# A change to a kernel

A Trainium2 kernel in Tile. Each change is traced through the code before it is run; then its result is given, and at the end why.

## The inputs

From the reference program:

~~~python
D_MODEL = 1024
BATCH = 1
SEQ = 512
DEPTH = 1
GDN_HEADS = 8
GDN_DK = 128
GDN_DV = 128
SSD_HEADS = 16
SSD_HEADDIM = 64
SSD_GROUPS = 2
SSD_STATE = 128
CONV_K = 4
CHUNK = 64
D_FF = 2816
FFN_CONV_K = 3
EPS = 1e-6
GDN_QK = GDN_HEADS * GDN_DK
GDN_V = GDN_HEADS * GDN_DV
SSD_D = SSD_HEADS * SSD_HEADDIM
SSD_BC = SSD_GROUPS * SSD_STATE
SSD_HPG = SSD_HEADS // SSD_GROUPS
MIX_WIDTH = GDN_V + SSD_D
GDN_CONV_CH = 2 * GDN_QK + GDN_V
SSD_CONV_CH = SSD_D + 2 * SSD_BC
IN_SPLITS = (GDN_QK, GDN_QK, GDN_V, GDN_V, GDN_HEADS, GDN_HEADS,
             SSD_D, SSD_D, SSD_BC, SSD_BC, SSD_HEADS)
D_IN_PROJ = sum(IN_SPLITS)
DEPTH_2 = 2
Q_BLOCK = 128
NORM_EPS = 1e-6
SB_HEADS = 8
SB_HEAD_DIM = 64
SB_WIDTH = SB_HEADS * SB_HEAD_DIM
POOL_WINDOWS = (2, 4, 8, 16)
POOL_GROUPS = len(POOL_WINDOWS)
POOL_WIDTH = D_MODEL - SB_WIDTH
POOL_GROUP_DIM = POOL_WIDTH // POOL_GROUPS
EVEN_IN_WIDTH = 3 * SB_WIDTH + POOL_WIDTH
EVEN_MIX_WIDTH = SB_WIDTH + POOL_WIDTH
GLA_HEADS = 4
def setup_inputs(seed=0):
    out = dict(first_inputs(seed))
    for name, value in second_inputs(seed + 1).items():
        if name != "x":
            out[name + "_2"] = value
    return out
def setup_inputs(seed=0):
    import zlib
    import numpy as np
    out = dict(_drawn_inputs(seed))
    spreads = {}
    factors = {'ffn_conv_b': 2.775,
     'mix_norm_even_2': 5.283,
     'sb_q_gain_2': 8.0,
     'sb_k_gain_2': 8.0,
     'mix_norm_odd_2': 4.386,
     'gla_b_a_2': 26.933,
     'gla_o_gain_2': 23.639,
     'ffn_norm_2': 4.37,
     'ffn_conv_b_2': 8.0}
    for name, (base, spread) in spreads.items():
        noise = np.random.default_rng([zlib.crc32(name.encode()), seed]).standard_normal(out[name].shape)
        drawn = base * np.exp(spread * noise) if base else spread * noise
        out[name] = __import__('jax').numpy.asarray(drawn.astype(out[name].dtype))
    for name, factor in factors.items():
        out[name] = (out[name] * factor).astype(out[name].dtype)
    return out
~~~

## The kernel

This version passes the check below.

~~~python
from contextlib import ExitStack
import numpy as np
import concourse.bass as bass
from concourse import mybir
from concourse._compat import with_exitstack
F32 = mybir.dt.float32
F32R = mybir.dt.float32r
I32 = mybir.dt.int32
AF = mybir.ActivationFunctionType
ALU = mybir.AluOpType
PSUM = bass.MemoryType.PSUM
DRAM = bass.MemoryType.DRAM
P = 128
S = 512
D = 1024
KB = D // P
NT = S // P
EPS = 1e-6
GDN_H = 8
SSD_H = 16
FF = 2816
FB = FF // P
PV = [
    ("pre_mix", 8), ("post_mix", 8), ("pre_ffn", 8), ("post_ffn", 8),
    ("gdn_cw", 24 * 4), ("ssd_cw", 12 * 4), ("ssd_cb", 12), ("gdn_nw", 1), ("ssd_nw", 8),
    ("f0_cw", 44 * 3), ("f0_cb", 44),
    ("mix_even", 8), ("sbq", 1), ("sbk", 1), ("pool_scale", 4),
    ("mix_odd", 8), ("gla_g", 2),
    ("ffn1", 8), ("f1_cw", 44 * 3), ("f1_cb", 44),
    ("ffn2", 8), ("f2_cw", 44 * 3), ("f2_cb", 44),
]
PVO = {}
_o = 0
for _n, _c in PV:
    PVO[_n] = _o
    _o += _c
NPV = _o
CST = [("ident", 128), ("tri", 128), ("ones", 128), ("lev", 2 * 64), ("b16", 8), ("i16", 16),
       ("vis", 128), ("later", 128), ("blk64", 128), ("suf64", 128), ("ind64", 2), ("cnt", 64)]
CSO = {}
_o = 0
for _n, _c in CST:
    CSO[_n] = (_o, _c)
    _o += _c
NCST = _o
def make_consts():
    i = np.arange(P)
    c = {}
    c["ident"] = np.eye(P)
    c["tri"] = (i[:, None] <= i[None, :])
    c["ones"] = np.ones((P, P))
    lev = []
    for l in range(4, 6):
        b = 1 << l
        left = i[(i // b) % 2 == 0]
        lev.append(((i[:, None] // (2 * b)) == (left[None, :] // (2 * b))) & (((i[:, None] // b) % 2) == 1))
    c["lev"] = np.concatenate(lev, axis=1)
    c["b16"] = (i[:, None] // 16 == np.arange(8)[None, :])
    c["i16"] = (i[:, None] % 16 == np.arange(16)[None, :])
    c["vis"] = (i[:, None] < i[None, :])
    c["later"] = (i[:, None] > i[None, :])
    c["blk64"] = (i[:, None] // 64 == i[None, :] // 64) / 64.0
    c["suf64"] = (i[:, None] > i[None, :]) & (i[:, None] // 64 == i[None, :] // 64)
    c["ind64"] = (i[:, None] // 64 == np.arange(2)[None, :])
    cnt = np.ones((4, 16))
    for g, w in enumerate((2, 4, 8, 16)):
        for t in range(w):
            cnt[g, t] = w / (t + 1.0)
    c["cnt"] = np.broadcast_to(cnt.reshape(1, 64), (P, 64))
    return np.ascontiguousarray(np.concatenate([np.asarray(c[n], np.float64) for n, _ in CST], axis=1).astype(np.float32))
class Prog:
    def __init__(s, ctx, tc, a):
        s.tc, s.nc, s.a = tc, tc.nc, a
        s.cp = ctx.enter_context(tc.tile_pool(name="cp", bufs=1))
        s.sb = ctx.enter_context(tc.tile_pool(name="sb", bufs=1))
        s.pp = ctx.enter_context(tc.tile_pool(name="pp", bufs=3, space=PSUM))
        s.pm = ctx.enter_context(tc.tile_pool(name="pm", bufs=5, space=PSUM))
        s.dr = ctx.enter_context(tc.tile_pool(name="dr", bufs=1, space=DRAM))
        s.n = 0
        s.phn = 0
        s.pre = []
        nc = s.nc
        s.cst = s.cp.tile([P, NCST], F32, name="cst")
        s.pv = s.cp.tile([P, NPV], F32, name="pv")
        nc.scalar.dma_start(s.pv, a["pv"])
        nc.gpsimd.dma_start(s.cst, a["cst"])
        s.laterR = s.cp.tile([P, P], F32R, name="laterR")
        nc.vector.tensor_copy(s.laterR, s.c("later"))
        s.onesR = s.cp.tile([P, P], F32R, name="onesR")
        nc.vector.tensor_copy(s.onesR, s.c("ones"))
        s.epsc = s.cp.tile([P, 1], F32, name="epsc")
        nc.vector.memset(s.epsc, EPS)
    def nm(s, p):
        s.n += 1
        return f"{p}{s.n}"
    def c(s, name):
        o, w = CSO[name]
        return s.cst[:, o:o + w]
    def p(s, name, i=0):
        o = PVO[name] + i
        return s.pv[:, o:o + 1]
    def phase(s, **bufs):
        s.nb = bufs
        s.phn += 1
        return s.tc.tile_pool(name=f"ph{s.phn}", bufs=1, reuse_waits="tile")
    def t(s, dt=F32, tag="t", role="t", w=S):
        return s.ph.tile([P, w], dt, tag=tag, bufs=s.nb[tag], name=s.nm(role + "_"))
    def act(s, dt=F32R):
        return s.sb.tile([P, S], dt, tag="act", bufs=NBUF["act"], name=s.nm("a"))
    def x8(s):
        return s.sb.tile([P, 4, S], F32, tag="x8", bufs=2, name=s.nm("x"))
    def small(s, w, tag=None, bufs=2):
        return s.ph.tile([P, w], F32, tag=tag or f"s{w}", bufs=bufs, name=s.nm("s"))
    def ps(s):
        return s.pp.tile([P, S], F32, tag="pp", bufs=3, name=s.nm("pp"))
    def pt(s, role="pm"):
        return s.pm.tile([P, S], F32, tag="pm", bufs=5, name=s.nm(role + "_"))
    def rsqrt(s, x, w, tag):
        v = s.nc.vector
        y = s.small(w, tag=tag + "y")
        t = s.small(w, tag=f"rs{w}")
        yi, xi = y.bitcast(I32), x.bitcast(I32)
        v.tensor_scalar(yi, xi, 1, None, ALU.logical_shift_right)
        v.tensor_scalar(yi, yi, -1, 0x5F3759DF, ALU.mult, ALU.add)
        for _ in range(3):
            v.tensor_mul(t, y, y)
            v.scalar_tensor_tensor(t, t, -0.5, x, ALU.mult, ALU.mult)
            v.scalar_tensor_tensor(y, t, 1.5, y, ALU.add, ALU.mult)
        return y
    def wload(s, src, f):
        nc = s.nc
        raw = s.sb.tile([P, 1024], F32, tag="wr", bufs=NBUF["wr"], name=s.nm("wr"))
        nc.sync.dma_start(raw[:, :f], src)
        hi = s.sb.tile([P, 1024], F32R, tag="wh", bufs=NBUF["wh"], name=s.nm("wh"))
        lo = s.sb.tile([P, 1024], F32R, tag="wl", bufs=NBUF["wl"], name=s.nm("wl"))
        nc.scalar.copy(hi[:, :f], raw[:, :f])
        nc.vector.tensor_sub(lo[:, :f], raw[:, :f], hi[:, :f])
        return hi, lo
    def prefetch(s, src):
        s.pre.append(s.wload(src[0], src[1] * P))
    def mm3(s, out, l, r, first, last):
        mm = s.nc.tensor.matmul
        mm(out, l[0], r[0], start=first, stop=False)
        mm(out, l[0], r[1], start=False, stop=False)
        mm(out, l[1], r[0], start=False, stop=last)
    def proj_fm(s, srcs, acts):
        ws = [(s.pre.pop(0) if s.pre else s.wload(ap, n * P), n) for ap, n in srcs]
        out = s.ps()
        k, tot = 0, len(acts)
        for (hi, lo), n in ws:
            for i in range(n):
                c = slice(i * P, (i + 1) * P)
                s.mm3(out, (hi[:, c], lo[:, c]), acts[k], k == 0, k == tot - 1)
                k += 1
        assert k == tot
        return out
    def proj_tm(s, srcs, acts, evac):
        ws = [s.wload(ap, 1024) for ap in srcs]
        for tb in range(NT):
            out = s.ps()
            tc_ = slice(tb * P, (tb + 1) * P)
            for k in range(KB):
                hi, lo = ws[k // 4]
                c = slice((k % 4) * 256, (k % 4) * 256 + 256)
                ah, al = acts[k]
                s.mm3(out[:, :256], (ah[:, tc_], al[:, tc_]), (hi[:, c], lo[:, c]), k == 0, k == KB - 1)
            evac(tb, out[:, :256])
    def split(s, src, scale):
        nc = s.nc
        hi, lo = s.act(), s.act()
        nc.scalar.activation(hi, src, AF.Copy, scale=scale)
        nc.vector.scalar_tensor_tensor(lo, src, scale, hi, ALU.mult, ALU.subtract)
        return hi, lo
    def split1(s, src, al=None, pool=False):
        nc = s.nc
        al = al or s.act
        hi, lo = al(), al()
        nc.scalar.copy(hi, src)
        (nc.gpsimd if pool else nc.vector).tensor_tensor(lo, src, hi, ALU.subtract)
        return hi, lo
    def prep_h(s, xs, gain, first=False):
        nc = s.nc
        acts = []
        acc = s.t(tag="u")
        for k, x in enumerate(xs):
            acts.append(s.split(x, s.p(gain, k)))
            sq = acc if k == 0 else s.t(tag="u")
            if first:
                nc.gpsimd.tensor_tensor(sq, x, x, ALU.mult)
            else:
                nc.scalar.activation(sq, x, AF.Square)
            if k:
                nc.vector.tensor_add(acc, acc, sq)
        return acts, acc
    def stats(s, acc):
        nc = s.nc
        ps = s.pt("st")
        for tb in range(NT):
            nc.tensor.matmul(ps[:, tb:tb + 1], acc[:, tb * P:(tb + 1) * P], s.c("ones")[:, 0:1], start=True, stop=True)
        m = s.small(NT, tag="stm")
        nc.vector.tensor_scalar(m, ps[:, :NT], 1.0 / D, EPS, ALU.mult, ALU.add)
        R = s.rsqrt(m, NT, "st")
        return R, s.bcast(R)
    def bcast(s, R):
        nc = s.nc
        dg = s.t(tag="u")
        nc.vector.tensor_tensor(dg.rearrange("p (a b) -> p a b", a=NT),
                                s.c("ident").unsqueeze(1).to_broadcast([P, NT, P]),
                                R.unsqueeze(2).to_broadcast([P, NT, P]), ALU.mult)
        pb = s.pt("bc")
        nc.tensor.matmul(pb, s.c("ones"), dg, start=True, stop=True)
        rb = s.sb.tile([P, S], F32, tag="rb", bufs=2, name=s.nm("rb"))
        nc.scalar.copy(rb, pb)
        return rb
    def scaled(s, ps, rb, tag="u"):
        u = s.t(tag=tag, role="u")
        s.nc.vector.tensor_tensor(u, ps, rb, ALU.mult)
        return u
    def conv(s, u, w, taps, bias=None, out=None):
        nc = s.nc
        c = out if out is not None else s.t(tag="u", role="c")
        if bias is None:
            nc.scalar.activation(c, u, AF.Copy, scale=w(taps - 1))
        else:
            nc.scalar.activation(c, u, AF.Identity, scale=w(taps - 1), bias=bias)
        for j in range(taps - 2, -1, -1):
            sh = taps - 1 - j
            nc.vector.scalar_tensor_tensor(c[:, sh:], u[:, :S - sh], w(j), c[:, sh:], ALU.mult, ALU.add)
        return c
    def ffn(s, X, gain, wu, wd, cw, cb):
        nc = s.nc
        acts, acc = s.prep_h(X, gain)
        R, rb = s.stats(acc)
        G = []
        def galloc():
            galloc.n += 1
            return s.act() if galloc.n <= NBUF["act"] - 16 else s.t(F32R, tag="g")
        galloc.n = 0
        for j in range(FB):
            cc = []
            for m in (j, FB + j):
                ps = s.proj_fm([(wu[m], KB)], acts)
                u = s.scaled(ps, rb)
                cc.append(s.conv(u, lambda t, m=m: s.p(cw, m * 3 + t), 3, bias=s.p(cb, m)))
            g, u = cc
            nc.scalar.activation(g, g, AF.Silu)
            nc.vector.tensor_mul(u, u, g)
            G.append(s.split1(u, galloc))
        for m in range(KB):
            ps = s.proj_fm([(wd[m][:, 0:1024], 8), (wd[m][:, 1024:1920], 7), (wd[m][:, 1920:2816], 7)], G)
            yield m, ps
    def add_res(s, X, gen):
        for m, ps in gen:
            s.nc.vector.tensor_add(X[m], X[m], ps)
        return X
    def post_norm(s, gen, gain, X, alloc, part=None):
        nc = s.nc
        acc = s.t(tag="u")
        F = []
        for m, ps in gen:
            if part is None:
                f = alloc()
                nc.scalar.copy(f, ps)
                fs = ps
            else:
                f = fs = part[m]
                nc.vector.tensor_add(f, f, ps)
            F.append(f)
            if m == 0:
                nc.scalar.activation(acc, fs, AF.Square)
            else:
                sq = s.t(tag="u")
                nc.scalar.activation(sq, fs, AF.Square)
                nc.vector.tensor_add(acc, acc, sq)
        R, rb = s.stats(acc)
        for m in range(KB):
            f = F[m]
            nc.vector.scalar_tensor_tensor(f, f, s.p(gain, m), rb, ALU.mult, ALU.mult)
            nc.vector.tensor_add(X[m], X[m], f)
        return X
    def new_x(s):
        a, b = s.x8(), s.x8()
        return [a[:, i, :] for i in range(4)] + [b[:, i, :] for i in range(4)]
    def load_x(s, X):
        for k in range(KB):
            s.nc.scalar.dma_start(X[k], s.a["x_t"][k])
    def mix1(s):
        nc, a = s.nc, s.a
        v, sc, te = nc.vector, nc.scalar, nc.tensor
        xs = [s.t() for _ in range(KB)]
        for k in range(KB):
            nc.sync.dma_start(xs[k], a["x_t"][k])
            if k % 4 == 0:
                s.prefetch((a["w_sm"][0], KB) if k == 0 else (a["w_qkvz"][0], KB))
        acts, acc = s.prep_h(xs, "pre_mix", first=True)
        R, rb = s.stats(acc)
        rv = s.cp.tile([P, 64], F32, name="rv")
        sc.dma_start(rv, a["rv"])
        ident = s.c("ident")
        tri_b = s.c("tri").unsqueeze(1).to_broadcast([P, NT, P])
        def v3(t, n=NT):
            return t.rearrange("p (a b) -> p a b", a=n)
        psm = s.proj_fm([(a["w_sm"][0], KB)], acts)
        usm = s.t()
        v.tensor_tensor(usm[0:32, :], psm[0:32, :], rb[0:32, :], ALU.mult)
        pst = s.pt("pst")
        for tb in range(NT):
            te.transpose(pst[:, tb * 32:(tb + 1) * 32], usm[0:32, tb * P:(tb + 1) * P], ident[0:32, 0:32])
        sp = s.small(128, tag="sp", bufs=1)
        sp3 = v3(sp)
        v.tensor_copy(sp, pst[:, 0:128])
        beta = s.small(32, tag="beta", bufs=1)
        beta3 = v3(beta)
        sc.activation(beta3, sp3[:, :, 0:8], AF.Exp, scale=-1.0)
        v.tensor_scalar(beta, beta, 1.0, None, ALU.add)
        v.reciprocal(beta, beta)
        yd = s.small(96, tag="yd", bufs=1)
        yd3 = v3(yd)
        v.tensor_tensor(yd3, sp3[:, :, 8:32], rv[:, 24:48].unsqueeze(1).to_broadcast([P, NT, 24]), ALU.add)
        ya = s.small(96, tag="ya", bufs=1)
        sc.activation(ya, yd, AF.Abs)
        sc.activation(ya, ya, AF.Exp, scale=-1.0)
        sc.activation(ya, ya, AF.Ln, bias=s.c("ones")[:, 0:1])
        dt = s.small(96, tag="dt", bufs=1)
        v.scalar_tensor_tensor(dt, yd, 0.0, ya, ALU.max, ALU.add)
        dt3 = v3(dt)
        na = s.small(24, tag="na", bufs=1)
        sc.activation(na, rv[:, 0:24], AF.Exp)
        g = s.small(96, tag="g", bufs=1)
        g3 = v3(g)
        v.scalar_tensor_tensor(g3, dt3, -1.0, na.unsqueeze(1).to_broadcast([P, NT, 24]), ALU.mult, ALU.mult)
        pgc = s.pt("pgc")
        te.matmul(pgc[:, 0:96], s.c("tri"), g, start=True, stop=True)
        te.matmul(pgc[:, 96:192], s.c("ones"), g, start=True, stop=True)
        gc = s.small(192, tag="gc", bufs=1)
        v.tensor_copy(gc, pgc[:, 0:192])
        dec = s.small(96, tag="dec", bufs=1)
        v.tensor_sub(dec, gc[:, 96:192], gc[:, 0:96])
        sc.activation(dec, dec, AF.Exp)
        eg = s.small(192, tag="eg", bufs=1)
        sc.activation(eg, gc, AF.Exp)
        neg = s.small(96, tag="neg", bufs=1)
        v.tensor_scalar(neg, eg[:, 0:96], -1.0, None, ALU.mult)
        gc3, dec3, egc3, egl3, neg3 = v3(gc[:, 0:96]), v3(dec), v3(eg[:, 0:96]), v3(eg[:, 96:192]), v3(neg)
        pgt = s.pt("pgt")
        for c in range(NT):
            te.matmul(pgt[0:24, c * P:(c + 1) * P], g3[:, c, :], s.c("tri"), start=True, stop=True)
        gct = s.t()
        v.tensor_copy(gct[0:24, :], pgt[0:24, :])
        gcd = s.dr.tile([24, S], F32, name="gcd")
        sc.dma_start(gcd, gct[0:24, :])
        def grow(h):
            r = s.t()
            nc.gpsimd.dma_start(r, gcd[h:h + 1, :].to_broadcast([P, S]))
            return r
        def decay(r, h):
            for c in range(NT):
                v.tensor_scalar(r[:, c * P:(c + 1) * P], r[:, c * P:(c + 1) * P], gc3[:, c, h:h + 1], 0.0, ALU.subtract, ALU.min)
            sc.activation(r, r, AF.Exp)
            return r
        def qkv_proj(m):
            ps = s.proj_fm([(a["w_qkvz"][m], KB)], acts)
            u = s.scaled(ps, rb)
            c = s.conv(u, lambda j: s.p("gdn_cw", m * 4 + j), 4, out=s.t(tag="q", role="qkv"))
            sc.activation(c, c, AF.Silu)
            return c
        def to_tok(f):
            ps = s.pt("ps")
            for c in range(NT):
                te.transpose(ps[:, c * P:(c + 1) * P], f[:, c * P:(c + 1) * P], ident)
            return v3(ps)
        levels = [s.c("lev")[:, l * 64:(l + 1) * 64] for l in range(2)]
        b16, i16 = s.c("b16"), s.c("i16")
        def left(t, b):
            return t.rearrange("p (m two b) -> p m two b", two=2, b=b)[:, :, 0, :]
        def sumsq(f, out, col):
            pk = to_tok(f)
            for c in range(NT):
                j = s.small(P, tag="r", bufs=3)
                sc.activation(j, pk[:, c, :], AF.Square, accum_out=out[:, col + c:col + c + 1])
            return pk
        def gdn(h, qf, kf, vf):
            ss = s.small(8, tag="ss", bufs=3)
            ptk = sumsq(kf, ss, 0)
            kd = s.t()
            v.tensor_tensor(v3(kd), ptk, dec3[:, :, h].unsqueeze(2).to_broadcast([P, NT, P]), ALU.mult)
            sumsq(qf, ss, 4)
            v.tensor_scalar(ss, ss, EPS, None, ALU.add)
            w2 = s.small(4, tag="w2", bufs=3)
            v.reciprocal(w2, ss[:, 0:4])
            v.tensor_mul(w2, w2, beta3[:, :, h])
            yield
            DT = grow(h)
            qe = s.t()
            sc.activation(qe, DT, AF.Exp)
            decay(DT, h)
            pg = s.pt("pg")
            for c in range(NT):
                cs = slice(c * P, (c + 1) * P)
                te.matmul(pg[:, cs], kf[:, cs], kf[:, cs], start=True, stop=True)
            B = s.t()
            for c in range(NT):
                cs = slice(c * P, (c + 1) * P)
                v.scalar_tensor_tensor(B[:, cs], pg[:, cs], w2[:, c:c + 1], DT[:, cs], ALU.mult, ALU.mult)
            E = s.t()
            E4 = E.rearrange("p (c m i) -> p c m i", c=NT, i=16)
            v.tensor_tensor(E4, B.rearrange("p (c m i) -> p c m i", c=NT, i=16),
                            b16.unsqueeze(1).unsqueeze(3).to_broadcast([P, NT, 8, 16]), ALU.mult)
            bd = s.small(64, tag="bd", bufs=3)
            v.tensor_reduce(v3(bd), E.rearrange("p (c m i) -> p c i m", c=NT, i=16), mybir.AxisListType.X, ALU.add)
            bdd = s.dr.tile([P, 64], F32, tag="bdd", bufs=4, name=s.nm("bdd"))
            nc.sync.dma_start(bdd, bd)
            AR = [s.act(F32), s.act(F32)]
            for z in range(2):
                nc.sync.dma_start(AR[z], bdd.rearrange("(m j) c -> m (j c)", m=8)[:, z * S:(z + 1) * S].unsqueeze(1).to_broadcast([8, 16, S]))
            yield
            pq = s.pt("pqk")
            for c in range(NT):
                cs = slice(c * P, (c + 1) * P)
                te.matmul(pq[:, cs], kf[:, cs], qf[:, cs], start=True, stop=True)
            v.tensor_mul(DT, pq, DT)
            nc.gpsimd.tensor_tensor(v3(DT), v3(DT), tri_b, ALU.mult)
            PT = DT
            v.tensor_mul(qe, qe, qf)
            rk = s.rsqrt(ss[:, 0:4], 4, "rk")
            nk = s.small(4, tag="nk", bufs=3)
            v.tensor_mul(nk, rk, ss[:, 0:4])
            eo = s.small(4, tag="eo", bufs=3)
            v.tensor_scalar(eo, ss[:, 4:8], float(P) * EPS, None, ALU.mult)
            nkv = s.t()
            v.tensor_tensor(v3(nkv), to_tok(vf), nk.unsqueeze(2).to_broadcast([P, NT, P]), ALU.mult)
            yield
            A4 = [t_.rearrange("p (j c i) -> p j c i", j=8, c=NT) for t_ in AR]
            Yc = s.small(64, tag="Yc", bufs=3)
            Y3 = v3(Yc)
            v.tensor_copy(Y3, i16.unsqueeze(1).to_broadcast([P, NT, 16]))
            tmp = s.small(64, tag="tmp", bufs=3)
            t3 = v3(tmp)
            for k in range(15):
                v.tensor_tensor(t3[:, :, k + 1:], A4[k // 8][:, k % 8, :, k + 1:], Y3[:, :, k:k + 1].to_broadcast([P, NT, 15 - k]), ALU.mult)
                v.tensor_sub(Y3[:, :, k + 1:], Y3[:, :, k + 1:], t3[:, :, k + 1:])
                if k % 4 == 3:
                    yield
            X, Y = s.t(), s.t()
            v.tensor_tensor(Y.rearrange("p (c m i) -> p c m i", c=NT, i=16),
                            Y3.unsqueeze(2).to_broadcast([P, NT, 8, 16]),
                            b16.unsqueeze(1).unsqueeze(3).to_broadcast([P, NT, 8, 16]), ALU.mult)
            def transp(dst, src, role):
                pY = s.pt(role)
                for c in range(NT):
                    te.transpose(pY[:, c * P:(c + 1) * P], src[:, c * P:(c + 1) * P], ident)
                sc.copy(dst, pY)
            transp(X, Y, "pX")
            yield
            for l, b in enumerate((16, 32)):
                pT = s.pt("pT")
                for c in range(NT):
                    cs = slice(c * P, (c + 1) * P)
                    te.matmul(pT[:, c * 64:(c + 1) * 64], B[:, cs], left(X[:, cs], b), start=True, stop=True)
                T = s.ph.tile([P, 256], F32, tag="T", bufs=3, name=s.nm("T"))
                v.tensor_tensor(v3(T), v3(pT[:, 0:256]), levels[l].unsqueeze(1).to_broadcast([P, NT, 64]), ALU.mult)
                pU = s.pt("pU")
                for c in range(NT):
                    te.matmul(pU[:, c * 64:(c + 1) * 64], Y[:, c * P:(c + 1) * P], T[:, c * 64:(c + 1) * 64], start=True, stop=True)
                Xl = left(X, b)
                v.tensor_sub(Xl, Xl, pU[:, 0:256].rearrange("p (m b) -> p m b", b=b))
                transp(Y, X, "pY")
                yield
            pT = s.pt("pT")
            for c in range(NT):
                te.matmul(pT[64:128, c * 64:(c + 1) * 64], B[0:64, c * P + 64:(c + 1) * P], X[0:64, c * P:c * P + 64], start=True, stop=True)
            T = s.ph.tile([P, 256], F32, tag="T", bufs=3, name=s.nm("T"))
            sc.copy(T[64:128, :], pT[64:128, 0:256])
            pU = s.pt("pU")
            for c in range(NT):
                te.matmul(pU[0:64, c * 64:(c + 1) * 64], T[64:128, c * 64:(c + 1) * 64], Y[64:128, c * P + 64:(c + 1) * P], start=True, stop=True)
            v.tensor_scalar(v3(Y)[0:64, :, 64:128], v3(pU[0:64, 0:256]), -1.0, None, ALU.mult)
            yield
            o = s.t()
            so = s.small(4, tag="so", bufs=3)
            st = None
            for c in range(NT):
                cs = slice(c * P, (c + 1) * P)
                if c == 0:
                    r = nkv[:, cs]
                else:
                    pk = s.pt("pk")
                    te.matmul(pk[:, :P], kf[:, cs], st, start=True, stop=True)
                    r = s.small(P, tag="r", bufs=3)
                    v.scalar_tensor_tensor(r, pk[:, :P], neg3[:, c, h:h + 1], nkv[:, cs], ALU.mult, ALU.add)
                pu = s.pt("pu")
                te.matmul(pu[:, :P], Y[:, cs], r, start=True, stop=True)
                vt = s.small(P, tag="vt", bufs=3)
                v.tensor_scalar(vt, pu[:, :P], w2[:, c:c + 1], None, ALU.mult)
                old = st
                if c < NT - 1:
                    pS = s.pt("pS")
                    te.matmul(pS[:, :P], kd[:, cs], vt, start=True, stop=True)
                    st = s.small(P, tag="st", bufs=4)
                    if c == 0:
                        v.tensor_copy(st, pS[:, :P])
                    else:
                        v.scalar_tensor_tensor(st, old, egl3[:, c, h:h + 1], pS[:, :P], ALU.mult, ALU.add)
                po = s.pt("po")
                if c > 0:
                    te.matmul(po[:, :P], qe[:, cs], old, start=True, stop=False)
                te.matmul(po[:, :P], PT[:, cs], vt, start=(c == 0), stop=True)
                v.tensor_copy(o[:, cs], po[:, :P])
                sq = s.small(P, tag="r", bufs=3)
                sc.activation(sq, o[:, cs], AF.Square, accum_out=so[:, c:c + 1])
                yield
            v.scalar_tensor_tensor(so, so, 1.0 / P, eo, ALU.mult, ALU.add)
            Ro = s.rsqrt(so, 4, "ro")
            v.tensor_tensor(v3(o), v3(o), Ro.unsqueeze(2).to_broadcast([P, NT, P]), ALU.mult)
            pf = s.pt("pfo")
            for c in range(NT):
                te.transpose(pf[:, c * P:(c + 1) * P], o[:, c * P:(c + 1) * P], ident)
            s.gdn_out[h] = pf
        s.gdn_out = {}
        oa = [None] * 8
        def z_proj(h):
            ps = s.proj_fm([(a["w_qkvz"][24 + h], KB)], acts)
            z = s.scaled(ps, rb)
            sc.activation(z, z, AF.Silu)
            return z
        def gate(h, z):
            f = s.act(F32)
            v.scalar_tensor_tensor(f, s.gdn_out.pop(h), s.p("gdn_nw"), z, ALU.mult, ALU.mult)
            oa[h] = f
        zs = [s.x8(), s.x8()]
        def zs_evac(m):
            def f(tb, ps):
                sc.activation(zs[m // 2][:, tb, (m % 2) * 256:(m % 2) * 256 + 256], ps, AF.Silu, scale=R[:, tb:tb + 1])
            return f
        live, nxt = [], 0
        qkv = {0: [qkv_proj(0), qkv_proj(8), qkv_proj(16)]}
        while live or nxt < GDN_H:
            if nxt < GDN_H and (not live or (len(live) < 2 and live[-1][2] >= STAG)):
                h = nxt
                live.append([h, gdn(h, *qkv.pop(h)), 0])
                nxt += 1
                next(live[-1][1])
                live[-1][2] += 1
                if nxt == GDN_H:
                    for m in range(4):
                        s.proj_tm([a["w_zs"][m, 0], a["w_zs"][m, 1]], acts, zs_evac(m))
                if nxt < GDN_H:
                    qkv[nxt] = [qkv_proj(nxt), qkv_proj(8 + nxt), qkv_proj(16 + nxt)]
            for e in list(live):
                try:
                    next(e[1])
                    e[2] += 1
                except StopIteration:
                    live.remove(e)
                    gate(e[0], z_proj(e[0]))
        def xbc(m):
            ps = s.proj_fm([(a["w_xbc"][m], KB)], acts)
            u = s.scaled(ps, rb)
            c = s.conv(u, lambda j: s.p("ssd_cw", m * 4 + j), 4, bias=s.p("ssd_cb", m), out=s.t(tag="q", role="xbc"))
            sc.activation(c, c, AF.Silu)
            return c
        os_ = []
        def hb(ap3, n=NT):
            return ap3.unsqueeze(3).to_broadcast([P, n, 2, 64])
        def v4(t, n=NT):
            return t.rearrange("p (a h b) -> p a h b", a=n, h=2)
        def ssd_prep(gi):
            Bf, Cf = xbc(8 + gi), xbc(10 + gi)
            Bt = s.t(tag="q", role="Bt")
            sc.copy(v3(Bt), to_tok(Bf))
            pc = s.pt("pc")
            for c in range(NT):
                cs = slice(c * P, (c + 1) * P)
                te.matmul(pc[:, cs], Bf[:, cs], Cf[:, cs], start=True, stop=True)
            CB = s.t(tag="q", role="CB")
            v.tensor_tensor(v3(CB), v3(pc), tri_b, ALU.mult)
            xdt, xD, xdd = [], [], []
            for ml in range(4):
                mb = gi * 4 + ml
                hsl = slice(2 * mb, 2 * mb + 2)
                csl = slice(8 + 2 * mb, 8 + 2 * mb + 2)
                f = xbc(mb)
                ptok = to_tok(f)
                p4 = ptok.rearrange("p a (h b) -> p a h b", h=2)
                x1, x2 = s.t(), s.act(F32)
                x3 = s.t(w=384, role="xd")
                v.tensor_tensor(v4(x1), p4, hb(dt3[:, :, csl]), ALU.mult)
                for hh in range(2):
                    sc.activation(v4(x2)[:, :, hh, :], p4[:, :, hh, :], AF.Copy, scale=rv[:, 48 + 2 * mb + hh:49 + 2 * mb + hh])
                nc.gpsimd.tensor_tensor(v4(x3, 3), v4(x1)[:, 0:3], hb(dec3[:, 0:3, csl], 3), ALU.mult)
                xdt.append(x1)
                xD.append(x2)
                xdd.append(x3)
            return Bf, Cf, Bt, CB, xdt, xD, xdd
        def ssd_core(gi, Bf, Cf, Bt, CB, xdt, xD, xdd):
            gsl = slice(8 + 8 * gi, 16 + 8 * gi)
            st = [None]
            for c in range(1, NT):
                pS = s.pt("pS")
                for ml in range(4):
                    te.matmul(pS[:, ml * P:(ml + 1) * P], Bt[:, (c - 1) * P:c * P], xdd[ml][:, (c - 1) * P:c * P], start=True, stop=True)
                n = s.t()
                if c == 1:
                    sc.copy(n, pS)
                else:
                    n8, o8 = (t.rearrange("p (h b) -> p h b", h=8) for t in (n, st[-1]))
                    v.tensor_tensor(n8, o8, egl3[:, c - 1, gsl].unsqueeze(2).to_broadcast([P, 8, 64]), ALU.mult)
                    v.tensor_add(n, n, pS)
                st.append(n)
            ssg = s.small(16, tag="ssg", bufs=2)
            ssg3 = ssg.rearrange("p (c m) -> p c m", c=NT)
            def lmat(ml):
                r = []
                for h in (8 + 8 * gi + 2 * ml, 9 + 8 * gi + 2 * ml):
                    M = decay(grow(h), h)
                    v.tensor_mul(M, M, CB)
                    r.append(M)
                return r
            Mn = lmat(0)
            for ml in range(4):
                mb = gi * 4 + ml
                csl = slice(8 + 2 * mb, 8 + 2 * mb + 2)
                py = s.pt("py")
                Ms, Mn = Mn, (lmat(ml + 1) if ml < 3 else None)
                for c in range(NT):
                    for hh in range(2):
                        o0 = c * P + hh * 64
                        te.matmul(py[:, o0:o0 + 64], Ms[hh][:, c * P:(c + 1) * P], xdt[ml][:, o0:o0 + 64], start=True, stop=True)
                po = s.pt("po")
                for c in range(1, NT):
                    te.matmul(po[:, c * P:(c + 1) * P], Cf[:, c * P:(c + 1) * P], st[c][:, ml * P:(ml + 1) * P], start=True, stop=True)
                y = xD[ml]
                v.tensor_add(y, y, py)
                yo = s.t(w=384, role="yo")
                v.tensor_tensor(v4(yo, 3), v4(po)[:, 1:4], hb(egc3[:, 1:4, csl], 3), ALU.mult)
                v.tensor_add(y[:, P:], y[:, P:], yo)
                v.tensor_mul(v3(y), v3(y), zs[gi][:, :, ml * P:(ml + 1) * P])
                for c in range(NT):
                    sq = s.small(P, tag="r", bufs=3)
                    sc.activation(sq, y[:, c * P:(c + 1) * P], AF.Square, accum_out=ssg3[:, c, ml:ml + 1])
            m4 = s.small(4, tag="m4", bufs=2)
            v.tensor_reduce(m4, ssg3, mybir.AxisListType.X, ALU.add)
            v.tensor_scalar(m4, m4, 1.0 / S, EPS, ALU.mult, ALU.add)
            Rg = s.rsqrt(m4, 4, "rg")
            for ml in range(4):
                y = xD[ml]
                for c in range(NT):
                    sc.activation(y[:, c * P:(c + 1) * P], y[:, c * P:(c + 1) * P], AF.Copy, scale=Rg[:, c:c + 1])
                pf = s.pt("pf")
                for c in range(NT):
                    te.transpose(pf[:, c * P:(c + 1) * P], y[:, c * P:(c + 1) * P], ident)
                of = s.t(role="os")
                sc.activation(of, pf, AF.Copy, scale=s.p("ssd_nw", gi * 4 + ml))
                os_.append(of)
        pr = ssd_prep(0)
        ssd_core(0, *pr)
        pr = ssd_prep(1)
        ssd_core(1, *pr)
        pa = [s.split1(f, pool=True) for f in oa]
        F = []
        for m in range(KB):
            ps = s.proj_fm([(a["w_o1"][m][:, 0:1024], 8)], pa)
            f = s.act(F32)
            sc.copy(f, ps)
            F.append(f)
        pb = [s.split1(f, pool=True) for f in os_[:4]]
        for m in range(KB):
            v.tensor_add(F[m], F[m], s.proj_fm([(a["w_o1"][m][:, 1024:1536], 4)], pb))
        pc = [s.split1(f) for f in os_[4:]]
        X = s.new_x()
        for k in range(KB):
            nc.sync.dma_start(X[k], a["x_t"][k])
        def out_gen():
            for m in range(KB):
                yield m, s.proj_fm([(a["w_o1"][m][:, 1536:2048], 4)], pc)
        return s.post_norm(out_gen(), "post_mix", X, None, part=F)
    def even(s, X):
        nc, a = s.nc, s.a
        v, sc, te = nc.vector, nc.scalar, nc.tensor
        acts, acc = s.prep_h(X, "mix_even")
        R, rb = s.stats(acc)
        ident = s.c("ident")
        sbq = s.small(1, tag="sbq", bufs=1)
        v.tensor_scalar(sbq, s.p("sbq"), 0.125, None, ALU.mult)
        def v3(t, n=NT):
            return t.rearrange("p (a b) -> p a b", a=n)
        def qk(m, gain):
            ps = s.proj_fm([(a["w_eqk"][m], KB)], acts)
            u = s.scaled(ps, rb)
            sq = s.t()
            sc.activation(sq, u, AF.Square)
            pm = s.pt("pm")
            te.matmul(pm, s.c("blk64"), sq, start=True, stop=True)
            ms = s.t()
            v.tensor_scalar(ms, pm, EPS, None, ALU.add)
            r = s.t()
            sc.activation(r, ms, AF.Ln)
            sc.activation(r, r, AF.Exp, scale=-0.5)
            v.tensor_mul(sq, r, r)
            v.scalar_tensor_tensor(sq, sq, -0.5, ms, ALU.mult, ALU.mult)
            v.scalar_tensor_tensor(r, sq, 1.5, r, ALU.add, ALU.mult)
            v.scalar_tensor_tensor(u, u, gain, r, ALU.mult, ALU.mult)
            return u
        V = [s.t() for _ in range(NT)]
        def v_evac(m):
            def f(tb, ps):
                v.tensor_scalar(V[tb][:, m * 256:(m + 1) * 256], ps, R[:, tb:tb + 1], None, ALU.mult)
            return f
        W = (512, 512, 256)
        loc = [(0, 0), (1, 0), (2, 0), (1, 384)]
        diag = {0: (0,), 1: (0, 384), 2: (0,)}
        def heads(mb, q, k):
            po = s.pt("po")
            for hh in range(2):
                rows = slice(hh * 64, hh * 64 + 64)
                pz = [s.pt("pz") for _ in range(3)]
                for kb in range(4):
                    g, o = loc[kb]
                    n = S - kb * P
                    te.matmul(pz[g][:, o:o + n], k[rows, kb * P:(kb + 1) * P], q[rows, kb * P:], start=True, stop=True)
                lfh, lfl, ls = [], [], []
                for g in range(3):
                    w = W[g]
                    z = pz[g][:, :w]
                    l_, f_ = s.t(), s.t()
                    l, f = l_[:, :w], f_[:, :w]
                    sc.activation(l, z, AF.Abs)
                    sc.activation(l, l, AF.Exp, scale=-1.0)
                    sc.activation(l, l, AF.Ln, bias=s.c("ones")[:, 0:1])
                    v.scalar_tensor_tensor(f, z, 0.0, l, ALU.max, ALU.add)
                    v.scalar_tensor_tensor(l, z, 0.0, l, ALU.min, ALU.subtract)
                    for o in diag[g]:
                        v.tensor_mul(f[:, o:o + P], f[:, o:o + P], s.c("vis"))
                    fh, fl = s.t(F32R), s.t(F32R)
                    sc.copy(fh[:, :w], f)
                    v.tensor_sub(fl[:, :w], f, fh[:, :w])
                    lfh.append(fh)
                    lfl.append(fl)
                    ls.append(l_)
                ws = []
                for g in range(3):
                    w = W[g]
                    pl = s.pt("pl")
                    seq = [(pl[:, :w], s.laterR, g, 0, w)]
                    for kb in range(4):
                        if loc[kb][0] != g:
                            continue
                        for jb in range(kb + 1, 4):
                            o = loc[kb][1] + (jb - kb) * P
                            n = S - jb * P
                            seq.append((pl[:, o:o + n], s.onesR, loc[jb][0], loc[jb][1], n))
                    for i, (out, m, gj, oj, n) in enumerate(seq):
                        te.matmul(out, m, lfh[gj][:, oj:oj + n], start=(i == 0), stop=False)
                        te.matmul(out, m, lfl[gj][:, oj:oj + n], start=False, stop=(i == len(seq) - 1))
                    wt = ls[g][:, :w]
                    v.tensor_sub(wt, wt, pl[:, :w])
                    sc.activation(wt, wt, AF.Exp)
                    for o in diag[g]:
                        v.tensor_mul(wt[:, o:o + P], wt[:, o:o + P], s.c("vis"))
                    ws.append(ls[g])
                h = 2 * mb + hh
                for tb in range(NT):
                    for kb in range(tb + 1):
                        g, o = loc[kb]
                        o += (tb - kb) * P
                        te.matmul(po[:, tb * P + hh * 64:tb * P + hh * 64 + 64], ws[g][:, o:o + P],
                                  V[kb][:, h * 64:h * 64 + 64], start=(kb == 0), stop=(kb == tb))
            ot = s.t()
            sc.copy(ot, po)
            pf = s.pt("pf")
            for c in range(NT):
                te.transpose(pf[:, c * P:(c + 1) * P], ot[:, c * P:(c + 1) * P], ident)
            return s.split1(pf)
        pw = s.t()
        nc.sync.dma_start(pw, a["pool_w"])
        def pool(g):
            ps = s.proj_fm([(a["w_exb"][g], KB)], acts)
            u = s.scaled(ps, rb)
            cur, sh = u, 1
            for _ in range(g + 1):
                n = s.t()
                v.tensor_add(n[:, sh:], cur[:, sh:], cur[:, :S - sh])
                v.tensor_copy(n[:, :sh], cur[:, :sh])
                cur, sh = n, sh * 2
            v.tensor_mul(cur[:, :16], cur[:, :16], s.c("cnt")[:, g * 16:(g + 1) * 16])
            v.scalar_tensor_tensor(u, cur, 1.0 / sh, u, ALU.mult, ALU.subtract)
            pp = s.pt("pp")
            te.matmul(pp, pw[:, g * P:(g + 1) * P], u, start=True, stop=True)
            return s.split(pp, s.p("pool_scale", g))
        oa, ob = [], []
        qs = [qk(0, sbq), qk(4, s.p("sbk"))]
        for m in range(2):
            s.proj_tm([a["w_ev"][m, 0], a["w_ev"][m, 1]], acts, v_evac(m))
        for mb in range(4):
            oa.append(heads(mb, *qs))
            if mb < 3:
                qs = [qk(mb + 1, sbq), qk(5 + mb, s.p("sbk"))]
        for g in range(4):
            ob.append(pool(g))
        for m in range(KB):
            src = a["w_oe"][m]
            ps = s.proj_fm_seq([(src[:, 512:1024], 4), (src[:, 0:512], 4)], ob + oa)
            v.tensor_add(X[m], X[m], ps)
    def proj_fm_seq(s, srcs, acts):
        return s.proj_fm(srcs, acts)
    def odd(s, X):
        nc, a = s.nc, s.a
        v, sc, te = nc.vector, nc.scalar, nc.tensor
        acts, acc = s.prep_h(X, "mix_odd")
        R, rb = s.stats(acc)
        def v3(t, n=NT):
            return t.rearrange("p (a b) -> p a b", a=n)
        pa = s.proj_fm([(a["w_ga"][0], KB)], acts)
        al = s.t()
        nc.gpsimd.memset(al[0:17, :], 1.0)
        v.tensor_tensor(al[0:16, :], pa[0:16, :], rb[0:16, :], ALU.mult)
        wa = s.t()
        nc.sync.dma_start(wa[0:17, :], a["w_a2"])
        la, ks = [], []
        KD = [s.t() for _ in range(NT)]
        for tb in range(NT):
            pz = s.pt("pz")
            te.matmul(pz, al[0:17, tb * P:(tb + 1) * P], wa[0:17, :], start=True, stop=True)
            l = s.t()
            sc.activation(l, pz, AF.Abs)
            sc.activation(l, l, AF.Exp, scale=-1.0)
            sc.activation(l, l, AF.Ln, bias=s.c("ones")[:, 0:1])
            v.scalar_tensor_tensor(l, pz, 0.0, l, ALU.min, ALU.subtract)
            la.append(l)
        pd = s.pt("pd")
        for h in range(4):
            for tb in range(NT):
                o = h * 8 + tb * 2
                te.matmul(pd[:, o:o + 2], la[tb][:, h * P:(h + 1) * P], s.c("ind64"), start=True, stop=True)
        dcy = s.small(32, tag="dcy", bufs=1)
        sc.activation(dcy, pd[:, :32], AF.Exp, scale=1.0 / 16.0)
        for tb in range(NT):
            px = s.pt("px")
            te.matmul(px, s.c("suf64"), la[tb], start=True, stop=True)
            sc.activation(KD[tb], px, AF.Exp, scale=1.0 / 16.0)
        def k_evac(m):
            def f(tb, ps):
                k = KD[tb][:, m * 256:(m + 1) * 256]
                v.scalar_tensor_tensor(k, ps, R[:, tb:tb + 1], k, ALU.mult, ALU.mult)
            return f
        for m in range(2):
            s.proj_tm([a["w_gk"][m, 0], a["w_gk"][m, 1]], acts, k_evac(m))
        oa = []
        for h in range(4):
            pq = s.proj_fm([(a["w_gq"][h], KB)], acts)
            q = s.scaled(pq, rb)
            V = s.t(), s.t()
            def v_evac(tb, ps):
                sc.activation(V[tb // 2][:, (tb % 2) * 256:(tb % 2) * 256 + 256], ps, AF.Copy, scale=R[:, tb:tb + 1])
            s.proj_tm([a["w_gv"][h, 0], a["w_gv"][h, 1]], acts, v_evac)
            po = [s.pt("po"), s.pt("po")]
            st = None
            for n in range(8):
                tb, half = n // 2, n % 2
                rows = slice(half * 64, half * 64 + 64)
                pS = s.pt("pS")
                te.matmul(pS[:, :256], KD[tb][rows, h * P:(h + 1) * P], V[tb // 2][rows, (tb % 2) * 256:(tb % 2) * 256 + 256],
                          start=True, stop=True)
                new = s.ph.tile([P, 256], F32, tag="T", bufs=3, name=s.nm("S"))
                if n == 0:
                    v.tensor_copy(new, pS[:, :256])
                else:
                    v.scalar_tensor_tensor(new, st, dcy[:, h * 8 + n:h * 8 + n + 1], pS[:, :256], ALU.mult, ALU.add)
                st = new
                for d in range(2):
                    te.matmul(po[d][:, n * 64:(n + 1) * 64], st[:, d * P:(d + 1) * P], q[:, n * 64:(n + 1) * 64], start=True, stop=True)
            sq, sq2 = s.t(), s.t()
            sc.activation(sq, po[0], AF.Square)
            sc.activation(sq2, po[1], AF.Square)
            v.tensor_add(sq, sq, sq2)
            pm = s.pt("pm")
            te.matmul(pm, s.c("ones"), sq, start=True, stop=True)
            ms = sq2
            v.tensor_scalar(ms, pm, 1.0 / 256.0, EPS * P, ALU.mult, ALU.add)
            r = s.t()
            sc.activation(r, ms, AF.Ln)
            sc.activation(r, r, AF.Exp, scale=-0.5)
            v.tensor_mul(sq, r, r)
            v.scalar_tensor_tensor(sq, sq, -0.5, ms, ALU.mult, ALU.mult)
            v.scalar_tensor_tensor(r, sq, 1.5, r, ALU.add, ALU.mult)
            for d in range(2):
                pr = s.proj_fm([(a["w_gr"][2 * h + d], KB)], acts)
                u = s.scaled(pr, rb)
                sc.activation(u, u, AF.Silu)
                v.tensor_mul(u, u, r)
                v.scalar_tensor_tensor(u, po[d], s.p("gla_g", d), u, ALU.mult, ALU.mult)
                oa.append(s.split1(u))
        for m in range(KB):
            ps = s.proj_fm([(a["w_oo"][m], KB)], oa)
            v.tensor_add(X[m], X[m], ps)
NBUF = {"act": 34, "wr": 3, "wh": 3, "wl": 3}
STAG = 7
MIX1 = {"u": 4, "q": 10, "t": 15}
FFN = {"u": 3, "g": 26}
EVEN = {"u": 4, "q": 6, "t": 22}
ODD = {"u": 4, "q": 6, "t": 22}
@with_exitstack
def body(ctx, tc, a, phases=("mix1", "ffn1", "even", "ffn2", "odd", "ffn3")):
    s = Prog(ctx, tc, a)
    nc = s.nc
    X = None
    for ph in phases:
        if X is None and ph != "mix1":
            X = s.new_x()
            s.load_x(X)
        if ph == "mix1":
            with s.phase(**MIX1) as s.ph:
                X = s.mix1()
        elif ph == "ffn1":
            with s.phase(**FFN) as s.ph:
                s.post_norm(s.ffn(X, "pre_ffn", a["w_up0"], a["w_dn0"], "f0_cw", "f0_cb"), "post_ffn", X,
                            lambda: s.act(F32))
        elif ph == "even":
            with s.phase(**EVEN) as s.ph:
                s.even(X)
        elif ph == "odd":
            with s.phase(**ODD) as s.ph:
                s.odd(X)
        elif ph == "ffn2":
            with s.phase(**FFN) as s.ph:
                s.add_res(X, s.ffn(X, "ffn1", a["w_up1"], a["w_dn1"], "f1_cw", "f1_cb"))
        elif ph == "ffn3":
            with s.phase(**FFN) as s.ph:
                s.add_res(X, s.ffn(X, "ffn2", a["w_up2"], a["w_dn2"], "f2_cw", "f2_cb"))
    for k in range(KB):
        nc.sync.dma_start(a["out"][k], X[k])
def cols(W):
    K, M = W.shape
    return np.ascontiguousarray(W.reshape(K // P, P, M // P, P).transpose(2, 1, 0, 3).reshape(M // P, P, K))
def cols_tm(W):
    K, M = W.shape
    return np.ascontiguousarray(W.reshape(2, 4, P, M // 256, 256).transpose(3, 0, 2, 1, 4).reshape(M // 256, 2, P, 1024))
def pvec(v):
    return np.asarray(v).reshape(-1, P).T
def layout(inp):
    i = {k: np.asarray(v) for k, v in inp.items()}
    o = {}
    o["x_t"] = np.ascontiguousarray(i["x"][0].T.reshape(KB, P, S))
    w = i["w_in"][0]
    o["w_qkvz"] = cols(w[:, :4096])
    o["w_zs"] = cols_tm(w[:, 4112:5136])
    o["w_xbc"] = cols(w[:, 5136:6672])
    sm = np.concatenate([w[:, 4096:4112], w[:, 6672:6688]], axis=1)
    o["w_sm"] = cols(np.concatenate([sm, np.zeros((D, 96), np.float32)], axis=1))
    o["w_o1"] = cols(i["w_out"][0])
    o["w_up0"], o["w_dn0"] = cols(i["w_up"][0]), cols(i["w_down"][0])
    for l in range(2):
        o[f"w_up{l+1}"], o[f"w_dn{l+1}"] = cols(i["ffn_w_up_2"][l]), cols(i["ffn_w_down_2"][l])
    we = i["w_in_even_2"][0]
    o["w_eqk"] = cols(we[:, :1024])
    o["w_ev"] = cols_tm(we[:, 1024:1536])
    o["w_exb"] = cols(we[:, 1536:])
    o["pool_w"] = np.ascontiguousarray(i["pool_w_2"][0].transpose(1, 0, 2).reshape(P, 512))
    o["w_oe"] = cols(i["w_out_even_2"][0])
    wo = i["w_in_odd_2"][0]
    o["w_gq"] = cols(wo[:, :512])
    o["w_gk"] = cols_tm(wo[:, 512:1024])
    o["w_gv"] = cols_tm(wo[:, 1024:2048])
    o["w_gr"] = cols(wo[:, 2048:3072])
    al = np.zeros((D, P), np.float32)
    al[:, :16] = wo[:, 3072:]
    o["w_ga"] = cols(al)
    o["w_a2"] = np.ascontiguousarray(np.concatenate([i["gla_w_a2_2"][0], i["gla_b_a_2"]], axis=0))
    o["w_oo"] = cols(i["w_out_odd_2"][0])
    rv = np.concatenate([i["gdn_a_log"][0], i["ssd_a_log"][0], i["gdn_dt_bias"][0], i["ssd_dt_bias"][0], i["ssd_d"][0]])
    o["rv"] = np.ascontiguousarray(np.broadcast_to(rv[None], (P, 64)))
    def cw(c):
        k, ch = c.shape
        return c.reshape(k, ch // P, P).transpose(2, 1, 0).reshape(P, -1)
    pv = {
        "pre_mix": pvec(i["pre_mix_norm"]), "post_mix": pvec(i["post_mix_norm"]),
        "pre_ffn": pvec(i["pre_ffn_norm"]), "post_ffn": pvec(i["post_ffn_norm"]),
        "gdn_cw": cw(i["gdn_conv_w"][0]), "ssd_cw": cw(i["ssd_conv_w"][0]), "ssd_cb": pvec(i["ssd_conv_b"]),
        "gdn_nw": pvec(i["gdn_norm_w"]), "ssd_nw": pvec(i["ssd_norm_w"]),
        "f0_cw": cw(i["ffn_conv_w"][0]), "f0_cb": pvec(i["ffn_conv_b"]),
        "mix_even": pvec(i["mix_norm_even_2"]),
        "sbq": pvec(np.concatenate([i["sb_q_gain_2"][0]] * 2)), "sbk": pvec(np.concatenate([i["sb_k_gain_2"][0]] * 2)),
        "pool_scale": pvec(i["pool_scale_2"]),
        "mix_odd": pvec(i["mix_norm_odd_2"]), "gla_g": pvec(i["gla_o_gain_2"]),
        "ffn1": pvec(i["ffn_norm_2"][0]), "f1_cw": cw(i["ffn_conv_w_2"][0]), "f1_cb": pvec(i["ffn_conv_b_2"][0]),
        "ffn2": pvec(i["ffn_norm_2"][1]), "f2_cw": cw(i["ffn_conv_w_2"][1]), "f2_cb": pvec(i["ffn_conv_b_2"][1]),
    }
    o["pv"] = np.ascontiguousarray(np.concatenate([pv[n] for n, _ in PV], axis=1))
    assert o["pv"].shape == (P, NPV)
    o["cst"] = make_consts()
    return o
_OUT = ((1, S, D), "float32")
def kernel(**inputs):
    import concourse.bacc as _bacc
    import concourse.tile as _tile
    from concourse.bass_utils import run_bass_kernel_spmd as _run
    nc = _bacc.Bacc("TRN2", target_bir_lowering=False, num_devices=1)
    arrays, a = {}, {}
    for name, arr in layout(inputs).items():
        arrays[f"in_{name}"] = arr
        a[name] = nc.dram_tensor(f"in_{name}", arr.shape, mybir.dt.from_np(arr.dtype), kind="ExternalInput").ap()
    a["out"] = nc.dram_tensor("out_t", (KB, P, S), F32, kind="ExternalOutput").ap()
    with _tile.TileContext(nc) as tc:
        body(tc, a)
    r = _run(nc, [arrays], core_ids=[0])
    got = r.results[0]["out_t"]
    return np.ascontiguousarray(got.reshape(D, S).T)[None]
~~~

## The check

Each version is built for the chip and then run in the instruction-level simulator with its race detector on. The run must end, and the outputs must be finite and agree with the reference within bounds. A version can fail by a data race, a semaphore race, a deadlock, NaN or inf, wrong values, a read of memory that it has not written, or a refusal by the build. The simulator fills memory that was never written with NaN and refuses most reads of bytes that still belong to an earlier tile. Tile gives a tile its slot at its first write; tiles of one tag take their slots in the order in which the code first writes them, while other ready work may be reordered; a deadlock over slots is found when the kernel is built. The race detector takes semaphore waits and drains, with what follows from them, as order. Queue order serves between TensorE's matmuls and transposes, except in the row-tile case below; on another engine it does not order a compute instruction's write after an earlier compute instruction's read, whatever the distance. It also counts as data races, when nothing orders them, two engines on one PSUM bank and 32-partition quadrant, reads included; two matmuls from different row tiles of one tiling mode into one bank and quadrant; and two Pool instructions in which different Q7 cores both read or both write the same 16 partitions, the cores being counted from each operand's start partition. A wait on an engine's compute instruction covers its earlier compute instructions. Most reads of SBUF or PSUM bytes last written under another tensor's name are refused, padding included.

## Change 1, to the kernel above

~~~diff
--- before.py
+++ after.py
@@ -652,10 +652,8 @@
                 of = s.t(role="os")
                 sc.activation(of, pf, AF.Copy, scale=s.p("ssd_nw", gi * 4 + ml))
                 os_.append(of)
-        pr = ssd_prep(0)
-        ssd_core(0, *pr)
-        pr = ssd_prep(1)
-        ssd_core(1, *pr)
+        ssd_core(0, *ssd_prep(0))
+        p0 = s.tc.cur_priority
         pa = [s.split1(f, pool=True) for f in oa]
         F = []
         for m in range(KB):
@@ -663,6 +661,8 @@
             f = s.act(F32)
             sc.copy(f, ps)
             F.append(f)
+        with s.tc.high_priority(offset=s.tc.cur_priority - p0):
+            ssd_core(1, *ssd_prep(1))
         pb = [s.split1(f, pool=True) for f in os_[:4]]
         for m in range(KB):
             v.tensor_add(F[m], F[m], s.proj_fm([(a["w_o1"][m][:, 1024:1536], 4)], pb))
~~~

### Trace

1. The diff by hunk.
 - Hunk 1 deletes the code that runs `ssd_prep(1)` and `ssd_core(1, ...)` before `pa`, keeps group 0 as one call, and records `p0 = s.tc.cur_priority`.
 - Hunk 2 writes group 1 after the `F` loop, under `s.tc.high_priority(offset=s.tc.cur_priority - p0)`.
 - Tags whose first-write order changes: `act` (34 slots), `wr`/`wh`/`wl` (3 each), `pp` (3 PSUM), `pm` (5), `q` (10), `t` (15). No shape, index or operand changes.

2. Data flow first: does anything between the two places read group 1's results? `pa` reads `oa` only, and `F[m]` reads `pa` and `w_o1[m][:, 0:1024]`. `os_[:4]` comes from group 0, and `os_[4:]` is read at `pc`, after the moved block. `os_` is still appended in the order group 0, group 1. The values are therefore the same if the program can be scheduled.

3. Priority: `high_priority` alters which ready instruction is preferred. It does not alter the order in which tiles of one tag are first written, which is the order of the code. So the slots must be counted in the new code order: `pa`, then `F[0..7]`, then `xD` of group 1.

4. `act` holders when `pa` begins. `prep_h` made 8 pairs in `acts`, 16 slots. `xbc` calls `s.proj_fm([(a["w_xbc"][m], KB)], acts)`, and `ssd_prep(1)` calls `xbc` for 9, 11, 4, 5, 6, 7, so all 16 stay live until the last of those projections. `oa` holds 8. Group 0's four `xD` tiles end with the transposes in `ssd_core(0)`, and the `AR` tiles ended with the GDN heads. That leaves 24 held.

5. `pa` by hand. Trip 0: `hi, lo = al(), al()` takes 24 to 26, then `oa[0]` is released after the subtract, 25. Trip 3 starts at 27, peaks at 29, ends at 28. Trip 7 starts at 31, peaks at 33, ends at 32. So `pa` itself fits in 34, leaving 16 slots for `acts` and 16 for `pa`.

6. `F` by hand. Every `F[m]` projection reads all eight pairs of `pa`, so none of `pa` is released before the projection for m = 7. `F[0]` takes slot 33 and `F[1]` slot 34. `F[2]`, at `f = s.act(F32)` and `sc.copy(f, ps)`, finds none free. All of `F` lives until `post_norm`. The demand is 16 + 16 + 8 = 40 against `NBUF = {"act": 34, ...}`.
 In the old order all `xbc` calls preceded `pa`, so `acts` could be released and the demand was 16 + 8.

7. Can either group of 16 be freed while `F[2]` waits? One candidate is to finish the `F` projections and free `pa`. `ps` of m = 2, 3, 4 fills the three `pp` slots, since each is read only by its own `sc.copy(f, ps)`, which waits for `act`. The projection of m = 5 then has no `pp` slot, so m = 5..7 cannot run and `pa` stays.

8. The other candidate is that raised priority lets the `xbc` projections run early and free `acts`. Their `out = s.ps()` is a `pp` tile coming after those of `F[5..7]` in code order, so it cannot be written first. Their weights meet the same queue: `wh` and `wl` have three slots, which the weights of m = 5, 6, 7 can fill, and these are freed only by projections that are blocked. `xbc(9)` cannot start, so `acts` stays.

9. The cycle closes: `F[2]`'s copy needs an `act` slot; that needs `xbc(9..7)` finished or `F[7]`'s projection finished; both need a `pp` slot; the `pp` slots are held by tiles whose copies are `F[2..4]`. Group 1's `x2 = s.act(F32)` is later still and offers no exit.

10. Remaining places, briefly. `q` in group 1 needs `Bf`, `Cf`, `Bt`, `CB` and up to four `f`, 8 of 10, so it is not the limit. The `pool=True` splits read and write SBUF only, so Pool touches no PSUM. No new operand form appears.

11. Weighing: values and operands are unchanged, so wrong values or an unwritten read have no source. The slot cycle depends on no timing, since every holder's release lies behind the waiting copy in tag order. It should be met while the kernel is being built. The only doubt is whether the priority block could alter the tag order; the stated rule says code order. The forecast is a deadlock over `act` and `pp` slots.

Verdict before the run: it deadlocks (chance of passing: 10 in 100).

### Result

The version deadlocked.

~~~text
DeadlockException: Deadlock detected!
Tile x1243_5709 (needed by I-5714, InstDMACopy from kernel.py::672) is waiting for a slot of tag 'x8' of pool 'sb' (bufs=2); all of that tag's slots are held by x1242_5708, x64_265.
Tile a1058_4801 (needed by I-4802, InstTensorCopy from kernel.py::662) is waiting for a slot of tag 'act' of pool 'sb' (bufs=34); all of that tag's slots are held by a1028_4672, a1029_4673, a1030_4676, a1031_4677, a1032_4680, a1033_4681, a1034_4684, a1035_4685, a1036_4688, a1037_4689, a1038_4692, a1039_4693, a1040_4696, a1041_4697, a1042_4700, a1043_4701, a1048_4735, a1053_4768, a16_111, a17_112, a18_116, a19_117, a21_123, a22_124, a24_130, a25_131, a27_137, a28_138, a30_144, a31_145, a33_151, a34_152, a36_158, a37_159.
Tile pp1072_4875 (needed by I-4876, InstMatmult from kernel.py::143) is waiting for a slot of tag 'pp' of pool 'pp' (bufs=3); all of that tag's slots are held by pp1057_4776, pp1062_4809, pp1067_4842.
Tile wh1085_4970 (needed by I-4972, InstTensorCopy from kernel.py::136) is waiting for a slot of tag 'wh' of pool 'sb' (bufs=3); all of that tag's slots are held by wh1070_4871, wh1075_4904, wh1080_4937.
Tile wr1110_5111 (needed by I-5112, InstDMACopy from kernel.py::133) is waiting for a slot of tag 'wr' of pool 'sb' (bufs=3); all of that tag's slots are held by wr1084_4968, wr1090_5007, wr1100_5060.
If the tiles on a line above must be live at the same time, raise bufs= for their tag or give some of them another tag.
  line 1003, in kernel: with _tile.TileContext(nc) as tc:
~~~

## Trying a fix

Steps 6 to 9 found it: `a1058` is `F[2]`; its tag is held by a16 to a38 (`acts`), a1028 to a1043 (`pa`), a1048 and a1053; `pp1072` and `wh1085` close the cycle. A repair must run `ssd_prep(1)`, the last reader of `acts`, before `pa`.

~~~diff
--- before.py
+++ after.py
@@ -654,4 +654,5 @@
                 os_.append(of)
         ssd_core(0, *ssd_prep(0))
+        pr = ssd_prep(1)
         p0 = s.tc.cur_priority
         pa = [s.split1(f, pool=True) for f in oa]
@@ -663,5 +664,5 @@
             F.append(f)
         with s.tc.high_priority(offset=s.tc.cur_priority - p0):
-            ssd_core(1, *ssd_prep(1))
+            ssd_core(1, *pr)
         pb = [s.split1(f, pool=True) for f in os_[:4]]
         for m in range(KB):
~~~

`acts` can now end before `pa`. During `F`, `act` holds 16 for `pa`, 4 for group 1's `xD` and 8 for `F`: 28 of 34. `ssd_core(1)` takes `t`, `pm` and small tiles, while `pa` and `F` take `act`, `pp` and weight tiles, so every tag's order is that of the passing kernel. `zs[1]` stays held until the core ends, before `X`. The remaining risk is what the priority block does to scheduling; it looks small. Chance of passing: 93 in 100.

The patched version passed the check.

The pass confirms that freeing `acts` first breaks the cycle; it was not run on a chip. The patch cures the fault but gives up moving `ssd_prep(1)`: only `ssd_core(1)` is still written late and raised. Two details of the cause are false. In "a16 to a38" the last name is a37, and "must run `ssd_prep(1)`" before `pa` asks too much: only its `xbc` calls read `acts`, and by step 5 `pa` fits beside `acts`, so by the count those calls need only come before the `F` loop. The message also names more `bufs` as a remedy. The try's sentence on `zs[1]` is slightly off as well: its last read is the `v.tensor_mul` of the `ml` = 3 trip, before the core ends, which changes nothing in the argument. No other place needs mending.

## Why change 1 failed

The deciding rule comes from the check's statement of Tile: tiles of one tag are first written in the order of the code, whatever the priority. Before change 1, every `xbc` call preceded `pa`, so `acts` could be freed before `F` filled its slots. Raising group 1's priority could not restore that order. The x8 line likely follows from the same stop: x64 is likely `zs[1]`, which the blocked group 1 still reads.

On a chip. The build stops while the instructions are being ordered, so no program exists and nothing reaches a chip.

The trace in hindsight. The forecast of a deadlock was right. Step 6 decided it, with 40 wanted against 34 and `F[2]` the first of `F` to be refused. Steps 7 and 8 hold as well: they named the `pp` and `wh` holders that close both exits.

Step 1 is false where it lists `pm`, "`q` (10), `t` (15)" among the tags whose first-write order changes: `pa` and `F` write none of these, so only `act`, `wr`, `wh`, `wl` and `pp` change order.

The slot counts of step 5 (33 at the peak, 32 at the end) recount correctly. The doubt in step 11 did not save the version: the priority block did not lift the deadlock.

To carry over. When a block is moved past another, with or without a raised priority, list the tiles that its reads still keep alive, add them to the tiles held in between, and walk each shared tag in code order, since priority does not change the order of first writes within a tag.
